# A change to a kernel

A Trainium2 kernel in Tile. Each change is traced through the code before it is run; then its result is given, and at the end why.

## The inputs

From the reference program:

~~~python
D_MODEL = 1024
BATCH = 1
SEQ = 512
DEPTH = 2
GRID_W = 64
CTX_LEN = 256
HEAD_DIM = 64
N_BRANCH = 4
BRANCH_WIDTH = D_MODEL // N_BRANCH
A_HEADS = BRANCH_WIDTH // HEAD_DIM
B_HEADS = BRANCH_WIDTH // HEAD_DIM
B_GROUPS = 2
B_STATE = 128
B_CONV = 5
C_HEADS = BRANCH_WIDTH // HEAD_DIM
NA_WIN_R = 8
NA_WIN_C = 16
NA_QBLK = 16
NA_KSPAN = 32
D_HEADS = BRANCH_WIDTH // HEAD_DIM
D_KV_HEADS = 2
D_KV_WIDTH = D_KV_HEADS * HEAD_DIM
Q_BLOCK = 128
ROPE_BASE = 10000.0
SCAN_CHUNK = 64
LN_EPS = 1e-6
FFN_HIDDEN = -(-8 * D_MODEL // (3 * 256)) * 256
SSD_CONV_CH = BRANCH_WIDTH + 2 * B_GROUPS * B_STATE
IN_SPLITS = ((BRANCH_WIDTH,) * 5
             + (BRANCH_WIDTH, SSD_CONV_CH, B_HEADS, B_HEADS)
             + (BRANCH_WIDTH,) * 3
             + (BRANCH_WIDTH, D_KV_WIDTH, D_KV_WIDTH)
             + (N_BRANCH * D_MODEL,))
IN_COLS = sum(IN_SPLITS)
IN_OFFSETS = [int(o) for o in np.cumsum(IN_SPLITS)[:-1]]
DEEPNORM_ALPHA = (2.0 * DEPTH) ** 0.25
~~~

The reference program's inputs, by name, type and shape:

~~~text
x: float32 [1, 512, 1024]
c: float32 [1, 1024]
ctx: float32 [1, 256, 1024]
c_ctx: float32 [1024]
ada_w: float32 [2, 1024, 6144]
ada_b: float32 [2, 6144]
w_in: float32 [2, 1024, 7688]
hgrn_lb: float32 [2, 2, 256]
hgrn_norm: float32 [2, 256]
ssd_conv_w: float32 [2, 5, 768]
ssd_conv_b: float32 [2, 768]
ssd_dt_bias: float32 [2, 2, 4]
ssd_a_log: float32 [2, 2, 4]
ssd_d: float32 [2, 4]
ssd_norm: float32 [2, 256]
na_rpb: float32 [2, 4, 15, 31]
q_norm: float32 [2, 64]
k_norm: float32 [2, 64]
w_branch: float32 [2, 4, 256, 1024]
w_out: float32 [2, 1024, 1024]
ln1_g: float32 [2, 1024]
ln1_b: float32 [2, 1024]
ffn_w_up: float32 [2, 1024, 5632]
ffn_w_down: float32 [2, 2816, 1024]
ln2_g: float32 [2, 1024]
ln2_b: float32 [2, 1024]
~~~

## The kernel

This version passes the check below. Parts that the changes do not touch are left out, as marked.

~~~python
import math
from contextlib import ExitStack
import numpy as np
import concourse.bass as bass
import concourse.tile as tile
from concourse import mybir
from concourse._compat import with_exitstack
from concourse.masks import make_identity
F32 = mybir.dt.float32
F32R = mybir.dt.float32r
U8 = mybir.dt.uint8
I32 = mybir.dt.int32
AF = mybir.ActivationFunctionType
ALU = mybir.AluOpType
AX = mybir.AxisListType
PSUM = bass.MemoryType.PSUM
DRAM = bass.MemoryType.DRAM
P = 128
D = 1024
KT = D // P
NL = 512
NC_ = 256
NT = NL + NC_
TI = NT // P
DEPTH = 2
NP = (4, 2, 3)
FILL0 = (9, 3, 1, 0, 1, 1)
FILL1 = (12, 2, 1, 0, 1, 1)
GRID_W = 64
HID = 2816
IN_COLS = 7688
ALPHA = (2.0 * DEPTH) ** 0.25
EPS = 1e-6
NEG = -1.0e30
O_AQ, O_AFF, O_AFB, O_AV, O_AG = 0, 256, 512, 768, 1024
O_BZ, O_BX, O_DT = 1280, 1536, 2304
O_CQ, O_CK, O_CV = 2312, 2568, 2824
O_DQ, O_DK, O_GATE = 3080, 3336, 3592
_c2 = -(0.5 ** (1 / 3))
_c1 = (-_c2 / 2) ** (1 / 3)
RS = (-((_c1 / 2) ** (1 / 3)), _c1, _c2)
RS_GUESS = float(1597463007 + math.log2(-RS[0]) * 2 ** 23 - 2 ** 31)
LEVELS = (64, 32, 16, 8, 4, 2, 1)
def host_constants():
# ... lines 45 to 56 left out
    tri[:, 5] = ((i[:, None] // 64) == (i[None, :] // 64)) / 64.0
    t = np.arange(NL)
    inv = (np.float32(10000.0) ** (-np.arange(16, dtype=np.float32) / np.float32(16))).astype(np.float32)
    ang = np.stack([(t // GRID_W).astype(np.float32)[:, None] * inv,
                    (t % GRID_W).astype(np.float32)[:, None] * inv], 1)
    rope = np.stack([np.cos(ang), np.sin(ang)], 1).astype(np.float32)
    rope = rope.reshape(NL // P, P, 2, 2, 16).transpose(1, 0, 2, 3, 4)
    colmask = np.zeros((16, 8, 3, 32), np.float32)
    for n, (c0, k0) in enumerate(((0, 0), (16, 8), (48, 32))):
        win0 = np.clip(c0 + np.arange(16) - 8, 0, GRID_W - 16)[:, None]
        kc = k0 + np.arange(32)[None, :]
        inw = (kc >= win0) & (kc < win0 + 16)
        colmask[:, :, n, :] = np.where(inw, np.float32(0), np.float32(NEG))[:, None, :]
# ... lines 70 to 73 left out
def block_kernel(ctx, tc, t, out, dbg=None):
    nc = tc.nc
    dbg = dbg or {}
    cur = [""]
    def mark(label):
        cur[0] = label
        dbg.get("mark", lambda label: None)(label)
    kp = ctx.enter_context(tc.tile_pool(name="kp", bufs=1))
    wt = ctx.enter_context(tc.tile_pool(name="wt", bufs=1))
    sm = ctx.enter_context(tc.tile_pool(name="sm", bufs=2))
    ps = ctx.enter_context(tc.tile_pool(name="ps", bufs=1, space=PSUM))
    dr = ctx.enter_context(tc.tile_pool(name="dr", bufs=1, space=DRAM))
    uid = [0]
    def nm(s):
        uid[0] += 1
        return f"{s}_{uid[0]}"
    def pm():
        return ps.tile([P, 512], F32, tag="pm", name=nm("pm"), bufs=2)
    def pl():
        return ps.tile([P, 512], F32, tag="pl", name=nm("pl"), bufs=2)
    def pq():
        return ps.tile([P, 512], F32, tag="pq", name=nm("pq"), bufs=3)
    pw_n = [0]
    def pw():
        pw_n[0] += 1
        return pl() if pw_n[0] % 2 else pq()
    def pacc():
        return ps.tile([P, 512], F32, tag="po", name=nm("po"), bufs=1)
    mm = nc.tensor.matmul
    ident = kp.tile([P, P], F32, name="ident")
    make_identity(nc, ident)
    masks = kp.tile([P, 6, 64], U8, name="masks")
    tri = kp.tile([P, 6, P], F32, name="tri")
    rope = kp.tile([P, NL // P, 2, 2, 16], F32, name="rope")
    colmask = kp.tile([P, 3, 32], F32, name="colmask")
    U, LGT, LGE, ULT, ONES, OBLK = (tri[:, n, :] for n in range(6))
    eps = kp.tile([P, 1], F32, name="eps")
    nc.vector.memset(eps, EPS)
    eps4 = kp.tile([P, 1], F32, name="eps4")
    nc.vector.memset(eps4, 4.0 * EPS)
    mhalf = kp.tile([P, 1], F32, name="mhalf")
    nc.vector.memset(mhalf, -0.5)
    NV = 60 + 12 + 4 + 4 + 8
    vec = kp.tile([P, NV], F32, name="vec")
    def load_constants(mf, vrow):
        nc.sync.dma_start(mf[:, :384], t["c_masks"].rearrange("p n s -> p (n s)"))
        nc.vector.tensor_copy(masks.rearrange("p n s -> p (n s)"), mf[:, :384])
        nc.sync.dma_start(tri, t["c_tri"])
        nc.sync.dma_start(rope, t["c_rope"])
        nc.sync.dma_start(colmask, t["c_colmask"])
        nc.vector.memset(vrow, 0.0)
        nc.sync.dma_start(vrow[0:60, :], t["ssd_conv_w"].rearrange("l j (c p) -> (l j c) p", p=P))
        nc.sync.dma_start(vrow[60:72, :], t["ssd_conv_b"].rearrange("l (c p) -> (l c) p", p=P))
        nc.sync.dma_start(vrow[72:76, :], t["hgrn_norm"].rearrange("l (c p) -> (l c) p", p=P))
        nc.sync.dma_start(vrow[76:80, :], t["ssd_norm"].rearrange("l (c p) -> (l c) p", p=P))
        nc.sync.dma_start(vrow[80:88, :], t["hgrn_lb"].rearrange("d l (c p) -> (d l c) p", p=P))
        pv = pm()
        nc.tensor.transpose(pv[:, :P], vrow, ident)
        nc.vector.tensor_copy(vec, pv[:, :NV])
    def convw(l, j, c):
        n = (l * 5 + j) * 6 + c
        return vec[:, n:n + 1]
    def convb(l, c):
        return vec[:, 60 + l * 6 + c:61 + l * 6 + c]
    def hnorm(l, c):
        return vec[:, 72 + l * 2 + c:73 + l * 2 + c]
    def snorm(l, c):
        return vec[:, 76 + l * 2 + c:77 + l * 2 + c]
    lbc = kp.tile([P, 3, 4], F32, name="lbc")
    def lower_bounds():
        e = sm.tile([P, 2, 2, 2], F32, tag="lb1", name=nm("lb1"))
        m = sm.tile([P, 2, 2], F32, tag="lb2", name=nm("lb2"))
        v = vec[:, 80:88].rearrange("p (d l c) -> p d l c", d=2, l=2)
        nc.vector.tensor_tensor(m, v[:, :, 0, :], v[:, :, 1, :], op=ALU.max)
        for l in range(2):
            nc.vector.tensor_tensor(e[:, :, l, :], v[:, :, l, :], m, op=ALU.subtract)
        nc.scalar.activation(e, e, AF.Exp)
        s = sm.tile([P, 2, 2], F32, tag="lb3", name=nm("lb3"))
        nc.vector.tensor_tensor(s, e[:, :, 0, :], e[:, :, 1, :], op=ALU.add)
        nc.vector.reciprocal(s, s)
        f = sm.tile([P, 2, 2], F32, tag="lb4", name=nm("lb4"))
        nc.vector.tensor_tensor(f, e[:, :, 1, :], s, op=ALU.mult)
        f2 = f.rearrange("p d c -> p (d c)")
        nc.vector.tensor_scalar(lbc[:, 0, :], f2, -1.0, 1.0, op0=ALU.mult, op1=ALU.add)
        nc.vector.tensor_scalar(lbc[:, 1, :], f2, 1.0, -1.0, op0=ALU.mult, op1=ALU.add)
        nc.vector.tensor_scalar(lbc[:, 2, :], f2, 1.0, 1e-18, op0=ALU.mult, op1=ALU.add)
    tiny = kp.tile([P, 1], F32, name="tiny")
    nc.vector.memset(tiny, 1e-18)
    WN = 1056
    def wload(src, a, b):
        wf = wt.tile([P, WN], F32, tag="wf", name=nm("wf"), bufs=2)
        wh = wt.tile([P, WN], F32R, tag="wh", name=nm("wh"), bufs=4)
        wl = wt.tile([P, WN], F32R, tag="wl", name=nm("wl"), bufs=4)
        n = 0
        for s in (src if isinstance(src, list) else [src]):
            k = s.shape[-1]
            nc.sync.dma_start(wf[:, :a * b].rearrange("p (a b) -> p a b", a=a)[:, :, n:n + k], s)
            n += k
        assert n == b
        nc.gpsimd.tensor_scalar(wh[:, :a * b], wf[:, :a * b], 1.0, 0.0, op0=ALU.mult, op1=ALU.add)
        nc.vector.tensor_tensor(wl[:, :a * b], wf[:, :a * b], wh[:, :a * b].bitcast(F32), op=ALU.subtract)
        return (wh[:, :a * b].rearrange("p (a b) -> p a b", a=a),
                wl[:, :a * b].rearrange("p (a b) -> p a b", a=a))
    def wchunk(w, cols, r0=0, nk=8):
        b = sum(n for _, n in cols)
        res = []
        for k0 in range(0, nk, 4):
            a = min(4, nk - k0)
            rows = w[r0 + k0 * P:r0 + (k0 + a) * P, :]
            src = [rows[:, c0:c0 + n].rearrange("(k p) c -> p k c", p=P) for c0, n in cols]
            h_, l_ = wload(src, a, b)
            for k in range(a):
                res.append((h_[:, k, :], l_[:, k, :]))
        pieces(ahead["n"], ahead["lim"])
        return res
    def mm3(po, lhs, rhs):
        n = len(lhs)
        for k in range(n):
            (ah, al), (bh, bl) = lhs[k], rhs[k]
            mm(po, ah, bh, start=(k == 0), stop=False)
            mm(po, ah, bl, start=False, stop=False)
            mm(po, al, bh, start=False, stop=(k == n - 1))
    CG = (0, NC_)
    LG = (NC_, NT)
    class H:
        def __init__(self, tl, nk):
            self.t = tl
            self.nk = nk
        def sl(self, c0, c1, k0=0, nk=None):
            nk = nk or self.nk
            return [(self.t[:, 0, k, c0:c1], self.t[:, 1, k, c0:c1]) for k in range(k0, k0 + nk)]
    def new_h(pool):
        return H(pool.tile([P, 2, KT, NT], F32R, tag="h", name=nm("h"), bufs=1), KT)
    def cm(W, col, h, groups, ps_=None):
        w = [(a[:, col:col + P], b[:, col:col + P]) for a, b in W]
        for g in groups:
            po = (ps_ or pl)()[:, :g[1] - g[0]]
            mm3(po, w, h.sl(*g))
            yield po, g
    def tm(W, col, n, h, i):
        po = pl()[:, :n]
        mm3(po, h.sl(i * P, (i + 1) * P), [(a[:, col:col + n], b[:, col:col + n]) for a, b in W])
        return po
    cT = kp.tile([P, KT, 16, 2], F32, name="cT")
    modc = {v: kp.tile([P, DEPTH, KT, 2], F32, name=f"modc{v}") for v in (0, 1, 3, 4)}
    garow = kp.tile([P, 256], F32, name="garow")
    def load_c(tp):
        cv = tp.tile([16, P], F32, name="cv")
        nc.sync.dma_start(cv[0:8, :], t["c"].rearrange("o (k p) -> (o k) p", p=P))
        nc.sync.dma_start(cv[8:16, :], t["c_ctx"].rearrange("(k p) -> k p", p=P))
        cs = tp.tile([16, P], F32, name="cs")
        nc.scalar.activation(cs, cv, AF.Silu)
        pv = pm()
        nc.tensor.transpose(pv[:, :16], cs, ident[:16, :16])
        nc.vector.tensor_copy(cT, pv[:, :16].rearrange("p (s k) -> p k s", s=2).unsqueeze(2).to_broadcast([P, KT, 16, 2]))
    ahead = {"todo": [(l, v) for l in range(DEPTH) for v in range(6)][2:], "gen": None, "n": 0, "lim": (0, 0), "w": None, "b": None}
    def ada(l, v):
        po = pacc()[:, :256]
        ab = ahead["b"]()
        for k in range(KT):
            mark(f'ada{v}')
            wf = ahead["w"]()
            nc.sync.dma_start(wf, t["ada_w"][l, k * P:(k + 1) * P, v * D:(v + 1) * D])
            if k == 0:
                for j in range(4):
                    c0 = v * D + j * 256
                    nc.scalar.dma_start(ab[32 * j:32 * j + 32, :], t["ada_b"][l:l + 1, c0:c0 + 256].broadcast_to([32, 256]))
            for j in range(4):
                mm(po[32 * j:32 * j + 32, :], cT[:, k].rearrange("p r s -> p (r s)"),
# ... lines 243 to 256 left out
    def pieces(n, until=(DEPTH, 0)):
        was = cur[0]
        while n > 0:
            if not ahead["todo"] or ahead["todo"][0] >= until:
                return
            if ahead["gen"] is None:
                ahead["gen"] = ada(*ahead["todo"][0])
            if next(ahead["gen"], 0) == 0:
                ahead["gen"] = None
                ahead["todo"].pop(0)
            else:
                n -= 1
            mark(was)
    def ada_to(l, v):
        pieces(10 ** 6, (l, v))
        if ahead["gen"] is not None:
            l, v = ahead["todo"][0]
            pieces(10 ** 6, (l, v + 1))
    def ada_tiles(w, b):
        ada_to(0, 0)
        ahead.update(w=w, b=b)
    def ada_w():
        return wt.tile([P, WN], F32, tag="wf", name=nm("wa"), bufs=2)[:, :D]
    def shift_scale(l, which):
        b, a = (modc[0], modc[1]) if which == 1 else (modc[3], modc[4])
        return (lambda k, s: a[:, l, k, s:s + 1], lambda k, s: b[:, l, k, s:s + 1])
    def gate_row(pool, l, which, s):
        g = pool.tile([P, D], F32, tag=f"grow{s}", name=nm("grow"), bufs=1)
        row = garow
        for hf in range(2):
            po = pm()
            for j in range(2):
                q = 32 * (2 * hf + j) + s
                mm(po[:, j * 256:(j + 1) * 256], ident[:, q:q + 1].to_broadcast([P, P]), row, start=True, stop=True)
            nc.scalar.copy(g[:, hf * 512:(hf + 1) * 512], po)
        return g
    def rsqrt(z, v, q):
        V = nc.vector
        V.tensor_scalar(z.bitcast(I32), v.bitcast(I32), -0.5, RS_GUESS, op0=ALU.mult, op1=ALU.add)
        one = z.shape[-1] == 1
        for c in RS:
            if one:
                V.scalar_tensor_tensor(q, z, v, z, op0=ALU.mult, op1=ALU.mult)
            else:
                V.tensor_tensor(q, z, z, op=ALU.mult)
                V.tensor_tensor(q, q, v, op=ALU.mult)
            V.scalar_tensor_tensor(z, q, -3.0 * c * c, z, op0=ALU.add, op1=ALU.mult)
    def rsqrt1(z, v):
        nc.gpsimd.tensor_tensor(z, v, mhalf, op=ALU.pow)
    def ln_stats(src, st=None):
        if st is None:
            st = sm.tile([P, 2, 6], F32, tag="st", name=nm("st"))
            for hf in range(2):
                nc.vector.bn_stats(st[:, hf, :], src[:, hf * 512:(hf + 1) * 512])
        mv = sm.tile([P, 5], F32, tag="mv", name=nm("mv"))
        nc.vector.bn_aggr(mv[:, 0:2], st)
        nc.vector.tensor_scalar(mv[:, 2:3], mv[:, 1:2], EPS, None, op0=ALU.add)
        rsqrt1(mv[:, 3:4], mv[:, 2:3])
        return mv[:, 0:1], mv[:, 3:4]
    def ln_apply(dst, src):
        m, rs = ln_stats(src)
        nb = sm.tile([P, 1], F32, tag="nb", name=nm("nb"))
        nc.vector.scalar_tensor_tensor(nb, m, -1.0, rs, op0=ALU.mult, op1=ALU.mult)
        nc.scalar.activation(dst, src, AF.Identity, scale=rs, bias=nb)
    def modulate(tp, h, i, xhs, fs, nd=0):
        s = 1 if i < 2 else 0
        for k2 in range(0, KT, 2):
            hf = tp.tile([P, 2, 2 * P], F32, tag="hf", name=nm("hf"), bufs=2)
# ... lines 325 to 329 left out
            for m in range(2):
                k = k2 + m
                if (k * nd) % 8 < nd:
                    nc.vector.tensor_scalar(hf[:, m], po[:, m], fs[0](k, s), fs[1](k, s), op0=ALU.mult, op1=ALU.add)
                else:
                    nc.scalar.activation(hf[:, m], po[:, m], AF.Identity, scale=fs[0](k, s), bias=fs[1](k, s))
            hi = h.t[:, 0, k2:k2 + 2, i * P:(i + 2) * P]
            nc.gpsimd.tensor_scalar(hi, hf, 1.0, 0.0, op0=ALU.mult, op1=ALU.add)
            nc.vector.tensor_tensor(h.t[:, 1, k2:k2 + 2, i * P:(i + 2) * P], hf, hi.bitcast(F32), op=ALU.subtract)
    def dump(name, ap):
        if name in dbg:
            nc.sync.dma_start(dbg[name], ap)
    def bcast_dram(ap1, n):
        return ap1.broadcast_to([P, n])
    def mixing(l, h, hpool, W0):
        last = l == DEPTH - 1
        w_in = t["w_in"][l]
        both = [CG, LG]
        qg = [LG] if last else both
        i0 = 2 if last else 0
        qtiles = list(range(i0, TI))
        a0 = 2 * i0
        with tc.tile_pool(name=f"mx{l}", bufs=1, reuse_waits="tile") as mp:
            GB = 1552
            def g6(name, dt=F32):
                return mp.tile([P, GB], dt, tag="g", name=nm(name), bufs=12)
            def s2(shape):
                n = int(np.prod(shape[1:]))
                tl = mp.tile([P, 512], F32, tag="s", name=nm("s"), bufs=11)[:, :n]
                if len(shape) == 2:
                    return tl
                names = ["a", "b", "c", "d"][:len(shape) - 1]
                return tl.rearrange(f"p ({' '.join(names)}) -> p {' '.join(names)}", **dict(zip(names, shape[1:])))
            def small(shape, name, dt=F32, bufs=2):
                return mp.tile(shape, dt, tag=name, name=nm(name), bufs=bufs)
            def tu(tl):
                return tl[:, :1536].rearrange("p (i u s) -> p i u s", i=6, u=2)
            def au(tl):
                return tl[:, :1536].rearrange("p (a s) -> p a s", a=12)
            def tiles_of(tl, g, u):
                return tu(tl)[:, g[0] // P:g[1] // P, u, :]
            def t3(ap):
                return ap.rearrange("p (i s) -> p i s", s=P)
            outs = {}
            def new_out(n):
                hi = g6(f"bo{n}h", F32R)
                lo = g6(f"bo{n}l", F32R)
                outs[n] = [x[:, :1536].rearrange("p (u s) -> p u s", u=2) for x in (hi, lo)]
                return outs[n]
            def hgrn_cols():
                mark("hgrn_cols")
                q, kf, kb, v = (g6(n) for n in ("aq", "akf", "akb", "av"))
                W = W0[0]
                W1 = W0[1]
                if l == 0:
                    for n, po in enumerate(W0[2]):
                        nc.scalar.activation(tiles_of((q, kf)[n // 2], LG, n % 2), t3(po), (AF.Copy, AF.Sigmoid)[n // 2])
                else:
                    acc = [pl(), pl(), pq(), pq()]
                    for g0 in (0, 256):
                        for n, po in enumerate(acc):
                            w = [(a[:, n % 2 * P:(n % 2 + 1) * P], b[:, n % 2 * P:(n % 2 + 1) * P]) for a, b in W0[n // 2]]
                            mm3(po[:, g0:g0 + 256], w, h.sl(NC_ + g0, NC_ + g0 + 256))
                    for n, po in enumerate(acc):
                        nc.scalar.activation(tiles_of((q, kf)[n // 2], LG, n % 2), t3(po), (AF.Copy, AF.Sigmoid)[n // 2])
                for g in [CG]:
                    for W_, tl, f in ((W, q, AF.Copy), (W1, kf, AF.Sigmoid)):
                        if l == 0 or tl is kf:
                            for u in range(2):
                                for po, _ in cm(W_, u * P, h, [g]):
                                    nc.scalar.activation(tiles_of(tl, g, u), t3(po), f)
                W = wchunk(w_in, [(O_AFB, 256)])
                for u in range(2):
                    for po, g in cm(W, u * P, h, both):
                        nc.scalar.activation(tiles_of(kb, g, u), t3(po), AF.Sigmoid)
                dtr = small([P, 2, TI, 4], "dtr", bufs=1)
                W = wchunk(w_in, [(O_AV, 256), (O_DT, 8)])
                for i in range(TI):
                    po = tm(W, 0, 264, h, i)
                    nc.scalar.copy(v[:, i * 256:(i + 1) * 256], po[:, :256])
                    nc.scalar.copy(dtr[:, :, i, :], po[:, 256:264].rearrange("p (d h) -> p d h", d=2))
                return q, kf, kb, v, dtr
            def hgrn_gate():
                mark("hgrn_gate")
                sp = dr.tile([2, P, NT], F32, tag=f"asp{l}", name=f"asp{l}")
                W = wchunk(w_in, [(O_AG, 256)])
                for u in range(2):
                    st = mp.tile([P, NT], F32, tag="gs", name=nm("ag"), bufs=2)
                    for po, g in cm(W, u * P, h, qg):
                        sg = st[:, g[0]:g[1]]
                        nc.scalar.activation(sg, po, AF.Tanh, scale=0.5)
                        nc.vector.scalar_tensor_tensor(sg, sg, 1.0, po, op0=ALU.add, op1=ALU.mult)
                    nc.scalar.dma_start(sp[u, :, qg[0][0]:], st[:, qg[0][0]:])
                return sp
            def hgrn(q, kf, kb, v):
# ... lines 425 to 427 left out
                for d, tl in ((0, kf), (1, kb)):
                    gl = g6("agl")[:, :1548].rearrange("p (a s) -> p a s", a=12)
                    B = g6("aB")[:, :1548].rearrange("p (a s) -> p a s", a=12)
# ... lines 431 to 449 left out
                S = []
# ... lines 451 to 487 left out
                for i2 in range(i0, TI, 2):
# ... lines 489 to 491 left out
                    def scores(pr, k_, q_, off=0):
                        for a in range(4):
                            for b in range(2):
                                kb_, qb_ = slice(b * 64, b * 64 + 64), slice((b ^ off) * 64, (b ^ off) * 64 + 64)
                                for hh in range(2):
                                    sl = slice(hh * 64, hh * 64 + 64)
                                    mm(pr[hh][kb_, a * 64:(a + 1) * 64], k_[sl, a, kb_], q_[sl, a, qb_], start=True, stop=True)
                        return [x[:, :256].rearrange("p (a s) -> p a s", a=4) for x in pr]
                    def block(x, b, off=0):
                        return x[b * 64:b * 64 + 64, :, (b ^ off) * 64:(b ^ off) * 64 + 64]
                    for li, hlf in enumerate(LEVELS):
                        E = [s2([P, 4, P]) for _ in range(2)]
                        nb = 64 // hlf
                        def vw(ap):
                            return ap.rearrange("p a (n w s) -> p a n w s", w=2, s=hlf)
# ... lines 507 to 580 left out
            def split_out(ob, u, src, ia):
                hi, lo = (x[:, u, ia * P:].rearrange("p (i s) -> p i s", s=P) for x in ob)
                nc.gpsimd.tensor_scalar(hi, src, 1.0, 0.0, op0=ALU.mult, op1=ALU.add)
                nc.vector.tensor_tensor(lo, src, hi.bitcast(F32), op=ALU.subtract)
            def ssd_cols():
                mark("ssd_cols")
                res = []
                RW = 776
                for n in range(3):
                    W = wchunk(w_in, [(O_BX + n * 256, 256)])
# ... lines 591 to 611 left out
            def ssd_gate():
                mark("ssd_gate")
                z = g6("bz")
                W = wchunk(w_in, [(O_BZ, 256)])
                for i in qtiles:
                    po = tm(W, 0, 256, h, i)
                    zi = z[:, i * 256:(i + 1) * 256]
                    nc.scalar.activation(zi, po, AF.Tanh, scale=0.5)
                    nc.vector.scalar_tensor_tensor(zi, zi, 1.0, po, op0=ALU.add, op1=ALU.mult)
                return z
            def tc_of(i):
                return i * P if i < 2 else 260 + (i - 2) * P
            def ssd_steps(dtr):
# ... lines 625 to 631 left out
                def dh(n):
                    return par[:, n, :].rearrange("p (d h) -> p d h", d=2).unsqueeze(2).to_broadcast(sh)
# ... lines 634 to 636 left out
                V = nc.vector
# ... lines 638 to 665 left out
            def ssd(xc, steps):
# ... lines 667 to 679 left out
                V = nc.vector
# ... lines 681 to 703 left out
                for i in qtiles:
                    c0 = tc_of(i)
                    bc4 = [P, 4, P]
                    G = [s2(bc4) for _ in range(2)]
                    M = s2(bc4)
# ... lines 709 to 760 left out
            def attend(n_out, u, i2, qk, va):
                lat = i2 >= 2
                V = nc.vector
# ... lines 764 to 787 left out
                PT = []
                for hh in both_:
# ... lines 790 to 798 left out
                    for b in range(3 if lat else 1):
# ... lines 800 to 805 left out
                        if b != 1:
                            for n, pt in list(enumerate(pts))[-2 if b else 0:]:
                                T_ = Pl[n - 1] if n else Pc.rearrange("p j s -> p (j s)")
# ... lines 809 to 819 left out
            def attend_near(n_out, u, i2, qk, va, bias):
                V = nc.vector
# ... lines 822 to 837 left out
                PT = []
                for hh in both_:
# ... lines 840 to 850 left out
                    T = []
# ... lines 852 to 868 left out
            KC = (0, 8, 24, 32)
            def na_cols():
# ... lines 871 to 879 left out
                W = wchunk(w_in, [(O_CV, 256)])
# ... lines 881 to 893 left out
                W = wchunk(w_in, [(O_CQ, 256)])
# ... lines 895 to 901 left out
                W = wchunk(w_in, [(O_CK, 256)])
# ... lines 903 to 905 left out
                return q3, k3, tiles, raw
            def na(q3, k3, vt, raw, fill):
                mark("na")
                new_out(2)
                for u in range(2):
# ... lines 911 to 916 left out
                    def bias(hh, i):
                        return tl[:, hh, (0, 1, 1, 2)[i - 2]].rearrange("p r c -> p (r c)")
                    def qk_ctx(out_, hh, i, c0, c1):
                        rows = slice(hh * 64, hh * 64 + 64)
                        mm(out_, q3[rows, u, i * P:(i + 1) * P], k3[rows, u, c0:c1], start=True, stop=True)
                    def qk_all(out_, hh, i):
                        qk_ctx(out_[:, 0:256], hh, i, 0, 256)
                    def qk_near(out_, hh, i):
                        rows = slice(hh * 64, hh * 64 + 64)
                        keys = k3[rows, u, NC_:].rearrange("p (r c) -> p r c", c=64)[:, :, KC[i - 2]:KC[i - 2] + 32]
                        mm(out_[:, 256:512], q3[rows, u, i * P:(i + 1) * P], keys, start=True, stop=True)
                    def va(hh, kt, i=None):
                        return vt[kt if i is None else 2 * i - 2 + kt][:, (2 * u + hh) * 64:(2 * u + hh + 1) * 64]
# ... lines 930 to 936 left out
            def gqa(fill, fill2):
# ... lines 938 to 946 left out
                V = nc.vector
                q4 = g6("dq4")[:, :1536].rearrange("p (i h e) -> p i h e", i=TI, h=4)
                W = wchunk(w_in, [(O_DK, 256)])
# ... lines 950 to 953 left out
                W = wchunk(w_in, [(O_DQ, 256)])
# ... lines 955 to 1006 left out
                for u in range(2):
                    def qk(out_, hh, i, c0, c1):
                        rows = slice(hh * 64, hh * 64 + 64)
                        mm(out_, qS[rows, u, i * P:(i + 1) * P], kS[rows, u, c0:c1], start=True, stop=True)
                    def va(hh, kt):
                        return v[:, kt, u * 64:u * 64 + 64]
# ... lines 1013 to 1016 left out
            gsp = dr.tile([4, 8, P, NT], F32, tag=f"gsp{l}", name=f"gsp{l}")
            glo, ghi = qg[0][0], NT
            GW = {}
            def gate_unit(n, j):
                mark('gates')
                if j % 2 == 0:
                    GW[n] = wchunk(w_in, [(O_GATE + n * 1024 + j * P, 256)])
                sg = mp.tile([P, NT], F32, tag="gs", name=nm("gs"), bufs=2)
                for po, g in cm(GW[n], (j % 2) * P, h, qg):
                    nc.scalar.activation(sg[:, g[0]:g[1]], po, AF.Tanh, scale=0.5)
                nc.scalar.dma_start(gsp[n, j, :, glo:ghi], sg[:, glo:ghi])
            units = [(n, j) for n in range(4) for j in range(8)]
            FILL = (FILL0, FILL1)[l]
            def fill(k=1):
                for _ in range(k):
                    if units:
                        gate_unit(*units.pop(0))
            ada_tiles(ada_w, lambda: mp.tile([P, 256], F32, tag="ab", name=nm("ab"), bufs=2))
# ... lines 1035 to 1058 left out
            for jp in range(4):
                W = wchunk(wb, [(jp * 256, 256)])
                for jj in range(2):
                    j = jp * 2 + jj
                    acc = {}
                    for n2 in range(2):
                        sg = g6("gld")[:, :1536].rearrange("p (n s) -> p n s", n=2)
                        nc.sync.dma_start(sg[:, :, glo:ghi], gsp[2 * n2:2 * n2 + 2, j, :, glo:ghi].rearrange("n p s -> p n s"))
                        for n in (2 * n2, 2 * n2 + 1):
                            w = [(a[:, jj * P:(jj + 1) * P], b[:, jj * P:(jj + 1) * P]) for a, b in W[2 * n:2 * n + 2]]
                            for g in qg:
                                po = (pl if g is CG else pq)()[:, :g[1] - g[0]]
                                mm3(po, w, [(outs[n][0][:, k, g[0]:g[1]], outs[n][1][:, k, g[0]:g[1]]) for k in range(2)])
                                tq = s2([P, g[1] - g[0]])
                                nc.vector.scalar_tensor_tensor(tq, sg[:, n % 2, g[0]:g[1]], 1.0, po, op0=ALU.add, op1=ALU.mult)
                                if g in acc:
                                    (nc.vector if g is CG else nc.gpsimd).tensor_tensor(tq, tq, acc[g], op=ALU.add)
                                acc[g] = tq
                    for g in qg:
                        hi = y.t[:, 0, j, g[0]:g[1]]
                        nc.scalar.activation(hi, acc[g], AF.Copy, scale=0.5)
                        nc.vector.scalar_tensor_tensor(y.t[:, 1, j, g[0]:g[1]], acc[g], 0.5, hi.bitcast(F32), op0=ALU.mult, op1=ALU.subtract)
        return y
    def to_tokens(pool, l, which, X, W_of, lhs_of, nk, tiles_, first, final, grows, fin, following):
        def part(t_, W, q):
            mark('w_out' if which == 1 else 'down')
            po = pw()[:, :256]
            mm3(po, lhs_of(t_), W)
            g = grows[1 if t_ < 2 else 0]
            cs = slice(q * 256, (q + 1) * 256)
            tmp = pool.tile([P, 256], F32, tag="tmp", name=nm("tmpo"), bufs=2)
            nc.vector.tensor_tensor(tmp, po, g[:, cs], op=ALU.mult)
            if first and not (final and q > 1):
                nc.vector.scalar_tensor_tensor(X[t_][:, cs], X[t_][:, cs], ALPHA, tmp, op0=ALU.mult, op1=ALU.add)
            else:
                nc.gpsimd.tensor_tensor(X[t_][:, cs], X[t_][:, cs], tmp, op=ALU.add)
            if final:
                nc.vector.bn_stats(st[t_][:, q, :], X[t_][:, cs])
        st = {t_: sm.tile([P, 4, 6], F32, tag="st4", name=nm("st4"), bufs=TI) for t_ in tiles_} if final else None
        for q in range(2 if final else 4):
            W = W_of(q)
            for t_ in tiles_:
                part(t_, W, q)
                if first and final and q == 1:
                    nc.scalar.activation(X[t_][:, 512:], X[t_][:, 512:], AF.Copy, scale=ALPHA)
        if final:
            W2, W3 = W_of(2), W_of(3)
            Wn = []
            for t_ in tiles_:
                if t_ not in tiles_[-2:]:
                    part(t_, W2, 2)
                elif t_ == tiles_[-2]:
# ... lines 1111 to 1123 left out
    hg = tc.tile_pool(name="h0", bufs=1, reuse_waits="tile")
    hpool = hg.__enter__()
    h = new_h(hpool)
    with tc.tile_pool(name="st", bufs=1, reuse_waits="tile") as tp:
        load_c(tp)
        def load_x(i):
            x0 = tp.tile([P, D], F32, tag="x0", name=nm("x0"), bufs=TI)
            src = t["ctx"][0, i * P:(i + 1) * P, :] if i < 2 else t["x"][0, (i - 2) * P:(i - 1) * P, :]
            nc.sync.dma_start(x0, src)
            return x0
        def load_a(q):
            A = {}
            for k4 in range(2):
                for v in range(2):
                    A[v, k4] = tp.tile([P, 4, 256], F32, tag="wa", name=nm("wa"), bufs=10)
                    nc.sync.dma_start(A[v, k4], t["ada_w"][0, k4 * 512:(k4 + 1) * 512, v * D + q * 256:v * D + (q + 1) * 256]
                                      .rearrange("(k p) c -> p k c", p=P))
            return A
        fs = shift_scale(0, 1)
        ab = tp.tile([P, 4, P], F32, name="ab0")
# ... lines 1144 to 1147 left out
        w_in = t["w_in"][0]
        def wpart(c0, k0):
            a, b = wload([w_in[k0 * P:(k0 + 4) * P, c0:c0 + 256].rearrange("(k p) c -> p k c", p=P)], 4, 256)
            return [(a[:, k, :], b[:, k, :]) for k in range(4)]
        def mod_vectors(q):
            mark("ada0")
            pa = pacc()
            for k in range(KT):
                for v in range(2):
                    for m in range(2):
                        r = slice(64 * v + 32 * m, 64 * v + 32 * m + 32)
                        mm(pa[r, :P], cT[:, k].rearrange("p r s -> p (r s)"), A[q][v, k // 4][:, k % 4, m * P:(m + 1) * P],
                           start=(k == 0), stop=(k == KT - 1))
            mo = tp.tile([P, P], F32, tag="mo", name=nm("mo"), bufs=2)
# ... lines 1162 to 1166 left out
        def mod_latent(q):
            for k in (2 * q, 2 * q + 1):
                po = pm()
                for i in range(4):
                    nc.tensor.transpose(po[:, i * P:(i + 1) * P], x0s[i + 2][:, k * P:(k + 1) * P], ident)
                hf = tp.tile([P, NL], F32, tag="hfl", name=nm("hf"), bufs=4)
                nc.scalar.activation(hf, po, AF.Identity, scale=fs[0](k, 0), bias=fs[1](k, 0))
                hi = h.t[:, 0, k, NC_:]
                nc.gpsimd.tensor_scalar(hi, hf, 1.0, 0.0, op0=ALU.mult, op1=ALU.add)
                nc.vector.tensor_tensor(h.t[:, 1, k, NC_:], hf, hi.bitcast(F32), op=ALU.subtract)
        def mod_context(q):
            po = pm()
            hf = tp.tile([P, NL], F32, tag="hfl", name=nm("hf"), bufs=4)
            hf, po = (x.rearrange("p (k s) -> p k s", k=2) for x in (hf, po))
            for kk in range(2):
                k = 2 * q + kk
                for i in range(2):
                    nc.tensor.transpose(po[:, kk, i * P:(i + 1) * P], x0s[i][:, k * P:(k + 1) * P], ident)
                if kk:
                    nc.scalar.activation(hf[:, kk], po[:, kk], AF.Identity, scale=fs[0](k, 1), bias=fs[1](k, 1))
                else:
                    nc.vector.tensor_scalar(hf[:, kk], po[:, kk], fs[0](k, 1), fs[1](k, 1), op0=ALU.mult, op1=ALU.add)
            hi = h.t[:, 0, 2 * q:2 * q + 2, :NC_]
            nc.gpsimd.tensor_scalar(hi, hf, 1.0, 0.0, op0=ALU.mult, op1=ALU.add)
            nc.vector.tensor_tensor(h.t[:, 1, 2 * q:2 * q + 2, :NC_], hf, hi.bitcast(F32), op=ALU.subtract)
        def products(q):
            mark("hgrn_cols")
            for k in (2 * q, 2 * q + 1):
                for n in range(4):
                    (wh, wl), c = W0[n // 2][k], (n % 2) * P
                    hh, hl = h.t[:, 0, k, NC_:], h.t[:, 1, k, NC_:]
                    mm(acc[n], wh[:, c:c + P], hh, start=(k == 0), stop=False)
                    mm(acc[n], wh[:, c:c + P], hl, start=False, stop=False)
                    mm(acc[n], wl[:, c:c + P], hh, start=False, stop=(k == KT - 1))
        x0s = {i: load_x(i) for i in range(2, TI)}
        A = [load_a(0)]
# ... lines 1203 to 1226 left out
    xdram = dr.tile([NL, D], F32, tag="xd", name="xdram")
    for l in range(DEPTH):
        last = l == DEPTH - 1
        tiles_ = [2, 3, 4, 5] if last else [2, 3, 4, 5, 0, 1]
        if f"h{l}" in dbg:
            nc.sync.dma_start(dbg[f"h{l}"], h.t[:, 0].bitcast(F32))
        y = mixing(l, h, hpool, Wn if l else W0)
        if f"y{l}" in dbg:
            nc.sync.dma_start(dbg[f"y{l}"][:, :, min(tiles_) * P:], y.t[:, 0, :, min(tiles_) * P:].bitcast(F32))
        with tc.tile_pool(name=f"ff{l}", bufs=1, reuse_waits="tile") as fp:
            if last:
                h2 = new_h(fp)
            else:
                hg2 = tc.tile_pool(name=f"h{l + 1}", bufs=1, side="right", reuse_waits="tile")
                hpool2 = hg2.__enter__()
                h2 = new_h(hpool2)
            fs2 = shift_scale(l, 2)
            X = {}
            for i in tiles_:
                X[i] = fp.tile([P, D], F32, tag=f"x{i}", name=nm("x"))
                if l == 0:
                    src = t["ctx"][0, i * P:(i + 1) * P, :] if i < 2 else t["x"][0, (i - 2) * P:(i - 1) * P, :]
                else:
                    src = xdram[(i - 2) * P:(i - 1) * P, :]
                nc.sync.dma_start(X[i], src)
            def rows_of(w):
                gr = fp.tile([P, D], F32, tag="lng", name=nm("lng"), bufs=1)
                br = fp.tile([P, D], F32, tag="lnb", name=nm("lnb"), bufs=1)
                nc.scalar.dma_start(gr, bcast_dram(t[f"ln{w}_g"][l:l + 1, :], D))
                nc.scalar.dma_start(br, bcast_dram(t[f"ln{w}_b"][l:l + 1, :], D))
                return gr, br
            def post(t_, gr, br, st, total=None):
                m, rs = ln_stats(X[t_], st)
                nc.vector.scalar_tensor_tensor(X[t_], X[t_], m, gr, op0=ALU.subtract, op1=ALU.mult)
                nc.vector.scalar_tensor_tensor(X[t_], X[t_], rs, br, op0=ALU.mult, op1=ALU.add, accum_out=total)
            xhs = []
            def norm_mod(t_, hdst, f, z):
                V = nc.vector
                xh = fp.tile([P, D], F32, tag="u", name=nm("xh"), bufs=2)
                V.tensor_scalar(z[:, 1:2], z[:, 0:1], -1.0 / D, None, op0=ALU.mult)
                nc.scalar.activation(xh, X[t_], AF.Square, bias=z[:, 1:2], accum_out=z[:, 2:3])
                nc.gpsimd.tensor_scalar(z[:, 2:3], z[:, 2:3], 1.0 / D, EPS, op0=ALU.mult, op1=ALU.add)
                rsqrt1(z[:, 3:4], z[:, 2:3])
                nc.gpsimd.tensor_tensor(z[:, 4:5], z[:, 1:2], z[:, 3:4], op=ALU.mult)
                nc.scalar.activation(xh, X[t_], AF.Identity, scale=z[:, 3:4], bias=z[:, 4:5])
                xhs.append(xh)
                if len(xhs) == 2:
                    modulate(fp, hdst, t_ - 1, xhs, f, 4 if t_ in tiles_[-2:] else 0)
                    xhs.clear()
            ada_tiles(ada_w, lambda: fp.tile([P, 256], F32, tag="ab", name=nm("ab"), bufs=1))
            gr, br = rows_of(1)
            grows = [gate_row(fp, l, 1, s) if not (last and s == 1) else None for s in range(2)]
            def fin1(t_, st):
                mark('fin1')
                z = sm.tile([P, 5], F32, tag="z", name=nm("z"))
                post(t_, gr, br, st, z[:, 0:1])
                dump(f"pn{l}_{t_}", X[t_])
                norm_mod(t_, h2, fs2, z)
            def w_up(n):
                return wchunk(t["ffn_w_up"][l], [(n * P, P), (HID + n * P, P)])
            Wn = to_tokens(fp, l, 1, X, lambda q: wchunk(t["w_out"][l], [(q * 256, 256)]),
                           lambda t_: y.sl(t_ * P, (t_ + 1) * P), KT, tiles_, True, True, grows, fin1, w_up)
            ada_to(l + 1, 0)
            ahead.update(n=NP[2], lim=(l + 1, 2))
            gr, br = rows_of(2)
            grows = [gate_row(fp, l, 2, s) if not (last and s == 1) else None for s in range(2)]
            groups = [LG] if last else [LG, CG]
            parts = [(0, 8), (8, 7), (15, 7)]
            hn = None
            for pi_, (k0, nk) in enumerate(parts):
                a = new_h(hpool)
                mark('up')
                Wu, ut = {}, {}
                def up(kk, gs_):
                    if kk not in Wu:
                        Wu[kk] = w_up(k0 + kk) if pi_ or kk > 1 else Wn[kk]
                        ut[kk] = fp.tile([P, D], F32, tag="u", name=nm("sg"), bufs=2)
                    sg = {}
                    for po, g in cm(Wu[kk], 0, h2, gs_, pw):
                        sg[g] = ut[kk][:, g[0]:g[1]]
                        nc.scalar.activation(sg[g], po, AF.Silu)
                    for po, g in cm(Wu[kk], P, h2, gs_, pw):
                        nc.vector.tensor_tensor(sg[g], po, sg[g], op=ALU.mult)
                        hi = a.t[:, 0, kk, g[0]:g[1]]
                        nc.scalar.copy(hi, sg[g])
                        nc.vector.tensor_tensor(a.t[:, 1, kk, g[0]:g[1]], sg[g], hi.bitcast(F32), op=ALU.subtract)
                if pi_ == 0:
                    for g in ((NC_, 512), (512, NT)) + (() if last else (CG,)):
                        up(0, [g])
                        up(1, [g])
                for kk in range(0 if pi_ else 2, nk):
                    up(kk, groups)
                if not last and pi_ == 1:
                    ada_to(l + 1, 2)
                    fsn = shift_scale(l + 1, 1)
                if pi_ == 1:
                    ahead["n"] = 0
                final = pi_ == 2
                if final and not last:
                    hn_box = []
                def fin2(t_, st):
                    mark('fin2')
                    z = None if last else sm.tile([P, 5], F32, tag="z", name=nm("z"))
                    post(t_, gr, br, st, None if last else z[:, 0:1])
                    if last:
                        nc.sync.dma_start(out[0, (t_ - 2) * P:(t_ - 1) * P, :], X[t_])
                    else:
                        if t_ >= 2:
                            nc.sync.dma_start(xdram[(t_ - 2) * P:(t_ - 1) * P, :], X[t_])
                        if not hn_box:
                            hn_box.append(new_h(hpool2))
                        norm_mod(t_, hn_box[0], fsn, z)
                Wn = to_tokens(fp, l, 2, X, lambda q: wchunk(t["ffn_w_down"][l], [(q * 256, 256)], r0=k0 * P, nk=nk),
                               lambda t_: a.sl(t_ * P, (t_ + 1) * P, 0, nk), nk, tiles_, pi_ == 0, final, grows, fin2,
                               lambda n: None if last else wchunk(t["w_in"][l + 1], [((O_AQ, O_AFF)[n], 256)]))
        hg.__exit__(None, None, None)
        if not last:
            h, hg, hpool = hn_box[0], hg2, hpool2
_INS = ['x', 'c', 'ctx', 'c_ctx', 'ada_w', 'ada_b', 'w_in', 'hgrn_lb', 'hgrn_norm', 'ssd_conv_w', 'ssd_conv_b',
        'ssd_dt_bias', 'ssd_a_log', 'ssd_d', 'ssd_norm', 'q_norm', 'k_norm', 'w_branch', 'w_out', 'ln1_g', 'ln1_b',
        'ffn_w_up', 'ffn_w_down', 'ln2_g', 'ln2_b']
_OUTS = [((1, 512, 1024), 'float32')]
def host_arrays(inputs):
    a = {n: np.ascontiguousarray(inputs[n]) for n in _INS}
    a["rpb_pad"] = np.pad(np.ascontiguousarray(inputs["na_rpb"].transpose(0, 2, 3, 1)).reshape(-1), 64)
    a.update(host_constants())
    return a
def kernel(**inputs):
    import concourse.bacc as _bacc
    from concourse.bass_utils import run_bass_kernel_spmd as _run
    nc = _bacc.Bacc("TRN2", target_bir_lowering=False, num_devices=1)
    host = host_arrays(inputs)
    arrays, args = {}, {}
    for name, a in host.items():
        arrays[f"in_{name}_dram"] = a
        args[name] = nc.dram_tensor(f"in_{name}_dram", a.shape, mybir.dt.from_np(a.dtype), kind="ExternalInput").ap()
    shape, dtype = _OUTS[0]
    o = nc.dram_tensor("out_0_dram", shape, mybir.dt.from_np(np.dtype(dtype)), kind="ExternalOutput").ap()
    with tile.TileContext(nc, schedule_with_timeline_sim=True) as tc:
        block_kernel(tc, args, o)
    r = _run(nc, [arrays], core_ids=[0])
    return r.results[0]["out_0_dram"]
~~~

## The check

Each version is built for the chip and then run in the instruction-level simulator with its race detector on. The run must end, and the outputs must be finite and agree with the reference within bounds. A version can fail by a data race, a semaphore race, a deadlock, NaN or inf, wrong values, a read of memory that it has not written, or a refusal by the build. The simulator fills memory that was never written with NaN and refuses most reads of bytes that still belong to an earlier tile. Tile gives a tile its slot at its first write; tiles of one tag take their slots in the order in which the code first writes them, while other ready work may be reordered; a deadlock over slots is found when the kernel is built.

## Change 1, to the kernel above

~~~diff
--- before.py
+++ after.py
@@ -193,6 +193,60 @@
             mm(po, ah, bh, start=(k == 0), stop=False)
             mm(po, ah, bl, start=False, stop=False)
             mm(po, al, bh, start=False, stop=(k == n - 1))
+    pair = {"n": 0}
+    def split(x):
+        if pair["n"] % 2 == 0:
+            pair["h"] = wt.tile([P, WN], F32R, tag="wh", name=nm("wh"), bufs=4)
+            pair["l"] = wt.tile([P, WN], F32R, tag="wl", name=nm("wl"), bufs=4)
+        c = 512 * (pair["n"] % 2)
+        pair["n"] += 1
+        hi, lo = (pair[q][:, c:c + 512].rearrange("p (k c) -> p k c", k=4) for q in "hl")
+        nc.scalar.copy(hi, x)
+        nc.vector.tensor_tensor(lo, x, hi.bitcast(F32), op=ALU.subtract)
+        return [(hi[:, k], lo[:, k]) for k in range(4)]
+    def t_sums(f, B, T):
+        V = nc.vector
+        for q, x in zip((11, 12, 22, 21), f):
+            (nc.gpsimd if q in (11, 21) else V).tensor_tensor(x, B[q][0].bitcast(F32), B[q][1].bitcast(F32), op=ALU.add)
+        f11, f12, f22, f21 = f
+        def put(n, x):
+            nc.scalar.copy(T[n][0], x)
+            V.tensor_tensor(T[n][1], x, T[n][0].bitcast(F32), op=ALU.subtract)
+        V.tensor_tensor(f11, f12, f11, op=ALU.subtract)
+        put(1, f11)
+        V.tensor_tensor(f12, f22, f12, op=ALU.subtract)
+        V.tensor_tensor(f22, f22, f11, op=ALU.subtract)
+        put(2, f22)
+        V.tensor_tensor(f21, f22, f21, op=ALU.subtract)
+        put(4, f21)
+        put(3, f12)
+    def seven(raw, F, cp, out_):
+        V, G, A = nc.vector, nc.gpsimd, nc.scalar
+        n = cp[0].shape[-1]
+        a11, a12, a21, a22 = (raw[:, 4 * k:4 * k + 4, m * P:(m + 1) * P] for m in range(2) for k in range(2))
+        p1, u2, u3, p5 = cp
+        def product(L, name):
+            po = pw()[:, :n]
+            mm3(po, L, F[name])
+            return po
+        L1 = split(a11)
+        A.copy(p1, product(L1, "11"))
+        L22 = split(a22)
+        V.tensor_tensor(a22, a21, a22, op=ALU.add)
+        A.copy(p5, product(split(a22), "t1"))
+        G.tensor_tensor(a21, a11, a21, op=ALU.subtract)
+        V.tensor_tensor(a11, a22, a11, op=ALU.subtract)
+        V.tensor_tensor(u2, p1, product(split(a11), "t2"), op=ALU.add)
+        L3 = split(a21)
+        z = product(L22, "t4")
+        V.tensor_tensor(u3, u2, product(L3, "t3"), op=ALU.add)
+        G.tensor_tensor(u2, u2, p5, op=ALU.add)
+        G.tensor_tensor(out_[3], u3, p5, op=ALU.add)
+        V.tensor_tensor(out_[2], u3, z, op=ALU.subtract)
+        L4 = split(a12)
+        V.tensor_tensor(out_[0], p1, product(L4, "21"), op=ALU.add)
+        G.tensor_tensor(a12, a12, a11, op=ALU.subtract)
+        V.tensor_tensor(out_[1], u2, product(split(a12), "22"), op=ALU.add)
     CG = (0, NC_)
     LG = (NC_, NT)
     class H:
@@ -1291,10 +1345,44 @@
             gr, br = rows_of(2)
             grows = [gate_row(fp, l, 2, s) if not (last and s == 1) else None for s in range(2)]
             groups = [LG] if last else [LG, CG]
-            parts = [(0, 8), (8, 7), (15, 7)]
+            parts = [(0, 8), (8, 8), (16, 6)] if last else [(0, 8), (8, 7), (15, 7)]
             hn = None
+            F = {}
+            def up2(kk):
+                if not F:
+                    Nl = NL // 2
+                    cols = (slice(NC_, NC_ + Nl), slice(NC_ + Nl, NT))
+                    B = {10 * k + n: [h2.t[:, q, 4 * k - 4:4 * k, cols[n - 1]] for q in range(2)] for k in (1, 2) for n in (1, 2)}
+                    T = {n: [x.t[:, q, k:k + 4, :NC_] for q in range(2)] for n, (x, k) in zip((1, 2, 3, 4), ((h2, 0), (h2, 4), (a, 0), (a, 4)))}
+                    f = [x[:, c:c + 1024] for x in (fp.tile([P, 2048], F32, tag="wx", name=nm("wx"), bufs=WX) for _ in range(2)) for c in (0, 1024)]
+                    t_sums([x.rearrange("p (k s) -> p k s", k=4) for x in f], B, T)
+                    for name, x in [(str(q), B[q]) for q in (11, 21, 22)] + [(f"t{n}", T[n]) for n in T]:
+                        F[name] = [(x[0][:, k], x[1][:, k]) for k in range(4)]
+                sg = fp.tile([P, D], F32, tag="u", name=nm("sg"), bufs=2)
+                o4 = sg.rearrange("p (q s) -> p q s", q=4)
+                for gu in range(2):
+                    c0 = gu * HID + (k0 + kk) * P
+                    raw = fp.tile([P, 2048], F32, tag="wx", name=nm("wx"), bufs=WX).rearrange("p (k c) -> p k c", k=8)
+                    for k in (0, 4):
+                        nc.sync.dma_start(raw[:, k:k + 4], t["ffn_w_up"][l, k * P:(k + 4) * P, c0:c0 + 256].rearrange("(k p) c -> p k c", p=P))
+                    cm_ = [fp.tile([P, 2, 2 * P], F32, tag="hf", name=nm("cp"), bufs=2) for _ in range(2)]
+                    cp = [x[:, q] for x in cm_ for q in range(2)]
+                    seven(raw, F, cp, cp if gu else [o4[:, q] for q in range(4)])
+                    for m in range(2):
+                        s_, c_ = o4[:, 2 * m:2 * m + 2], cm_[m]
+                        if not gu:
+                            nc.scalar.activation(s_, s_, AF.Silu)
+                        else:
+                            nc.gpsimd.tensor_tensor(s_, c_, s_, op=ALU.mult)
+                            s_ = s_.rearrange("p n s -> p (n s)")
+                            hi = a.t[:, 0, kk + m, NC_:]
+                            nc.scalar.copy(hi, s_)
+                            nc.vector.tensor_tensor(a.t[:, 1, kk + m, NC_:], s_, hi.bitcast(F32), op=ALU.subtract)
+            WX = 2
+            a = None
             for pi_, (k0, nk) in enumerate(parts):
-                a = new_h(hpool)
+                if a is None or not last:
+                    a = new_h(hpool)
                 mark('up')
                 Wu, ut = {}, {}
                 def up(kk, gs_):
@@ -1314,8 +1402,12 @@
                     for g in ((NC_, 512), (512, NT)) + (() if last else (CG,)):
                         up(0, [g])
                         up(1, [g])
-                for kk in range(0 if pi_ else 2, nk):
-                    up(kk, groups)
+                if last:
+                    for kk in range(0 if pi_ else 2, nk, 2):
+                        up2(kk)
+                else:
+                    for kk in range(0 if pi_ else 2, nk):
+                        up(kk, groups)
                 if not last and pi_ == 1:
                     ada_to(l + 1, 2)
                     fsn = shift_scale(l + 1, 1)
~~~

### Trace

1. The diff, hunk by hunk.
- `split`: puts two [P,4,128] pairs into one `wh`/`wl` tile (tags of pool `wt`, 4 slots each, 1056 columns), with parity in `pair["n"]`.
- `t_sums`: rebuilds four B quadrants into `f`, forms four sums, and writes them as F32R hi/lo into `T`.
- `seven`: seven products through `pw()` (tag `pl` 2 banks, `pq` 3), edits `raw` in place, uses four work areas `cp`.
- `parts`: for the last layer (0,8), (8,8), (16,6).
- `up2`: new tag `wx` (2 x 8 KiB), tags `u` and `hf` reused, context columns of `h2` and `a` hold T.
- `a` is made once for the last layer; the loop calls `up2` in steps of two.

2. Is the algebra right? The generator runs m outside and k inside, so `a11,a12,a21,a22` are (m0,k0), (m0,k1), (m1,k0), (m1,k1). Matmul takes the stationary operand already transposed, so these are the A blocks. `B` keys 10k+n select k-chunks 4k-4..4k-1 and token columns 256:512 or 512:768.
`t_sums`: f11 = B12-B11 = T1; f12 = B22-B12 = T3; f22 = B22-T1 = T2; f21 = T2-B21 = T4. The zip order (11,12,22,21) equals the unpack order `f11, f12, f22, f21`, and `put` uses numbers 1,2,4,3 for T1,T2,T4,T3.
`seven`: P1 = A11·B11; S1 = A21+A22 with T1 gives P5; S3 = A11-A21; S2 = S1-A11 with T2; u2 = P1+P6; z = A22·T4; u3 = u2+P7. C22 = u3+P5, C21 = u3-z, C11 = P1+A12·B21, C12 = u2+P5+(A12-S2)·B22. This is the Winograd form.

3. Does an in-place edit destroy an operand too early? `split(a22)` precedes `V.tensor_tensor(a22, a21, a22...)`, so L22 keeps the old A22. `a21` is overwritten after S1 read it, `a11` after S3 read it, and `a12` after L4 was split. At gu=1 `out_` is `cp` itself: u2 takes p5 before `out_[3]` overwrites p5; `out_[3]` reads u3 before `out_[2]` overwrites it; p1 is last read by the write to `out_[0]`. The cross-engine edges (VectorE, GpSimd, ScalarE on one tile) are recorded by Tile from the accesses. Values survive.

4. Who owns the T bytes? T1 and T2 go to `h2.t[:, q, 0:4 / 4:8, :NC_]`, T3 and T4 to the same places in `a`. For l=1 `tiles_` is [2,3,4,5]; `modulate` gets i = 2 and 4 and writes columns 256:512 and 512:768. `up` and `up2` write `a` from column 256, and `a.sl` is read for t_ >= 2. Columns 0:256 of both are otherwise idle. F persists over the three parts: does T3 in `a` survive? `if a is None or not last` keeps the one tile, and `F` is filled once, after `up(0)` and `up(1)` have written `a`. A later part's writes to columns 256: wait on the down products that read them, by Tile's WAR edges. That closes it.

5. Are B and T complete before use? h2's hi and lo at columns 256:768 are written for all k by `modulate`; the left-out lines there are the transposes. `f` is [P,1024] viewed as [P,4,256], matching B. All f parts are written before being subtracted. No unwritten read appears.

6. Could the `wh`/`wl` slots deadlock? Seven splits per call: first call, tile 0 = L1,L22; tile 1 = S1,S2; tile 2 = L3,L4; tile 3 = S4 and the next call's L1; tile 4 = L22,S1; and so on. Tile 4 can take slot 0, free once z's product has read L22, which precedes it in code. Nothing needs more than four live tiles. Parts run 3, 4 and 3 `up2` calls, so 42, 56 and 42 splits: all even, so no half-filled tile crosses into the `wchunk` of `to_tokens`. Before the first split, `Wn[0]` and `Wn[1]` hold four slots, released by `up(0)` and `up(1)`, which depend on no split.

7. The other tags. `wx`: two f tiles, then raw; raw of the first gu waits for the last reader of one of them, `put(4, f21)` or `put(3, f12)`, which depend only on B and f. A middle trip reuses the slot of the raw two calls back. `hf`: both slots are taken per gu; first writes are p1 (cm_[0]) then p5 (cm_[1]), the allocation order, and gu=1 waits for gu=0's reads to end. `u`: one `sg` per `up2`, two slots. No circle.

8. PSUM: z stays live while the t3 product takes a bank of the other tag from `pw()`; with 2 and 3 banks the next use of z's tag is after `out_[2]` in code, and a second bank exists anyway. Each group has 12 matmuls, start on the first and stop on the last, in its own bank, N=256. The Trainium skill's PSUM page lets VectorE take one tensor input from PSUM and bars GpSimd; every sum with a product has one PSUM input on VectorE, and all `G` and `nc.gpsimd` lines name SBUF tiles only.

9. Shapes and operand types. Splits are [P,4,128] into 512 columns at offset 0 or 512, below 1056. `o4` is [P,4,256]; `o4[:, 2m:2m+2]` is C(m,1),C(m,2), side by side, as is `cm_[m]`; flattened to 512 tokens they match `a.t[:, 0, kk+m, NC_:]`. All matmul operands are F32R tiles written as F32R by copy or subtraction; sums read them through `bitcast(F32)`. The last column of weights is 2816+(16+4)*128+256 = 5632, exactly 2·HID. Down rows: 8+8+6 = 22 chunks; nk=8 gives two loads of 4 x 256 = 1024 columns, nk=6 gives 4 and 2.

10. Does 16 KiB more fit? Bytes per partition, printed tiles only: kp 8480, wt 10 x 4224 = 42240, sm about 1152, the h pool holding `a` 49152. ff1: h2 49152, X 16384, u 8192, ln rows 8192, one gate row 4096, hf 4096, tmp 2048, ab up to 1024, wx 16384 = 109568. Total 210592. The SBUF page gives 224-16 = about 208 KiB, leaving about 2,200. Left-out lines in `ada` and `to_tokens` could add small tiles. The same sum for ff0, which passes, is 206496, so unseen common tiles of over about 2,200 bytes are the remaining doubt; nothing printed overflows.

11. Python names: `WX` and `a` are bound before `up2` is called; `F` is fresh per layer; at l=0 the `a is None or not last` branch makes a new tile each part, as before. Accuracy: each T sum is formed in fp32 and split into hi and lo, and one Winograd level only adds a few fp32 roundings, on silu inputs of one layer.

12. No fault is established. The riskiest new access is T kept in `a`'s context columns across parts; `if a is None or not last` closes it. The tight space sum is the main reserve. A pass is expected.

Verdict before the run: it passes the check (chance of passing: 85 in 100).

### Result

The version passed the check. It also gave the right result on a Trainium2 chip.

## Why change 1 passed

A near version deadlocked:

~~~text
DeadlockException: Deadlock detected!
Tile wf_2953_21908 (needed by I-21911, InstDMACopy from kernel.py::170) is waiting for a slot of tag 'wf' of pool 'wt' (bufs=2); all of that tag's slots are held by wf_2939_21784, wf_2942_21790.
Tile wx_2850_20983 (needed by I-20987, InstTensorTensor from kernel.py::213) is waiting for a slot of tag 'wx' of pool 'ff1' (bufs=2); all of that tag's slots are held by wx_2848_20981, wx_2849_20982.
If the tiles on a line above must be live at the same time, raise bufs= for their tag or give some of them another tag.
  line 1465, in kernel: with tile.TileContext(nc, schedule_with_timeline_sim=True) as tc:
~~~

From that version to this one (the hunks that bear on the fault; 3 others are left out):

~~~diff
--- before.py
+++ after.py
@@ -1363,5 +1355,5 @@
                     B = {10 * k + n: [h2.t[:, q, 4 * k - 4:4 * k, cols[n - 1]] for q in range(2)] for k in (1, 2) for n in (1, 2)}
                     T = {n: [x.t[:, q, k:k + 4, :NC_] for q in range(2)] for n, (x, k) in zip((1, 2, 3, 4), ((h2, 0), (h2, 4), (a, 0), (a, 4)))}
-                    f = [fp.tile([P, 2048], F32, tag="wx", name=nm("wx"), bufs=WX)[:, c:c + 1024] for _ in range(2) for c in (0, 1024)]
+                    f = [x[:, c:c + 1024] for x in (fp.tile([P, 2048], F32, tag="wx", name=nm("wx"), bufs=WX) for _ in range(2)) for c in (0, 1024)]
                     t_sums([x.rearrange("p (k s) -> p k s", k=4) for x in f], B, T)
                     for name, x in [(str(q), B[q]) for q in (11, 21, 22)] + [(f"t{n}", T[n]) for n in T]:
~~~

The likeliest break was the scratch in `t_sums`, which needs at least three of its four 1024-column arrays alive at once while tag `wx` has two slots (`WX = 2`). The line that keeps it right is `f = [x[:, c:c + 1024] for x in (fp.tile([P, 2048], ...) for _ in range(2)) for c in (0, 1024)]`: two tiles, each cut into two halves.

The near version wrote `fp.tile(...)[:, c:c + 1024] for _ in range(2) for c in (0, 1024)`. That calls `fp.tile` once per half: four 2048-column tiles for two slots. The zip order makes the third one f22. The message fits: `wx_2850_20983`, needed by InstTensorTensor I-20987, waits while `wx_2848_20981` and `wx_2849_20982` hold the slots. Those two, f11 and f12, cannot be released, because `V.tensor_tensor(f12, f22, f12, ...)` and `V.tensor_tensor(f22, f22, f11, ...)` still read them and need f22 first.

The `wf` line is likely a consequence: later weight loads stand behind `wh`/`wl` slots that the blocked splits must take first. The message does not show that link.

The rule is in the message and the check's text: tiles live together must not exceed their tag's `bufs`. With two tiles, the first `raw` tiles wait only for the last reads of those two, in `put(4, f21)` and `put(3, f12)`, which need no `raw`.

The trace in hindsight. The forecast was right. Step 7 decided it: two f tiles, with `raw` waiting on the last reader of one of them. Step 12 ranked T in `a` above this, although the near version failed at `wx`.

No step that bears on the verdict proves false. Step 11 is too narrow where it says silu inputs: with `gu` at 1, `seven` also forms the factor that multiplies the silu. Recounted: seven splits per call give 42, 56 and 42 per part; the last weight column is 5632; printed tiles total 210592 bytes, about 2,200 below the limit of about 208 KiB.

Step 10 left room for tiles in left-out lines of `ada` and `to_tokens`; the pass settles that the space fits. Step 5 rested partly on left-out lines of `modulate`, though its writes to `h` are printed. Step 11's accuracy claim was an estimate; the simulator and chip results settle it for the tested inputs.

To carry over. When a change draws scratch views from a small tag, count how many times the comprehension calls `tile()`, not how many views it yields, and compare the tiles needed together with `bufs`.
